# A change to a kernel

A Trainium2 kernel in Tile. Each change is traced through the code before it is run; then its result is given, and at the end why.

## The inputs

From the reference program:

~~~python
D_MODEL = 1024
BATCH = 1
SEQ = 1024
DEPTH = 2
CTX_LEN = 256
GRID_W = 64
NORM_EPS = 1e-6
D_MIX = D_MODEL
RG_WIDTH = D_MIX // 4
SSD_WIDTH = D_MIX // 4
DA_WIDTH = D_MIX - RG_WIDTH - SSD_WIDTH
RG_HEADS = 4
RG_BLOCK = RG_WIDTH // RG_HEADS
RG_CONV = 4
RG_C = 8.0
SSD_HEADDIM = 64
SSD_HEADS = SSD_WIDTH // SSD_HEADDIM
SSD_GROUPS = 2
SSD_STATE = 64
SSD_CONV = 4
SSD_CHUNK = 128
SSD_XBC = SSD_WIDTH + 2 * SSD_GROUPS * SSD_STATE
DA_HEADS = 4
DA_HEAD_DIM = DA_WIDTH // (2 * DA_HEADS)
DA_V_DIM = 2 * DA_HEAD_DIM
ROPE_BASE = 10000.0
Q_BLOCK = 128
D_FF = ((8 * D_MODEL + 3 * 256 - 1) // (3 * 256)) * 256
IN_SIZES = (RG_WIDTH, RG_WIDTH, SSD_WIDTH, SSD_XBC, 2 * SSD_HEADS, DA_WIDTH, DA_WIDTH, DA_HEADS * DA_V_DIM)
D_IN = sum(IN_SIZES)
IN_OFFSETS = tuple(int(v) for v in np.cumsum(IN_SIZES)[:-1])
kernel_name = "hybrid_rglru_ssd_diffattn_dit_block"
F32 = jnp.float32
~~~

The reference program's inputs, by name, type and shape:

~~~text
x: float32 [1, 1024, 1024]
c: float32 [1, 1024]
ctx: float32 [1, 256, 1024]
c_ctx: float32 [1024]
w_mod: float32 [2, 1024, 6144]
b_mod: float32 [2, 6144]
norm1_g: float32 [2, 1024]
w_in: float32 [2, 1024, 2824]
rg_conv_w: float32 [2, 4, 256]
rg_conv_b: float32 [2, 256]
rg_w_a: float32 [2, 2, 4, 64, 64]
rg_b_a: float32 [2, 2, 256]
rg_w_x: float32 [2, 2, 4, 64, 64]
rg_b_x: float32 [2, 2, 256]
rg_lambda: float32 [2, 2, 256]
ssd_conv_w: float32 [2, 4, 512]
ssd_conv_b: float32 [2, 512]
ssd_dt_bias: float32 [2, 2, 4]
ssd_a_log: float32 [2, 2, 4]
ssd_d: float32 [2, 4]
ssd_norm_g: float32 [2, 256]
da_lambda: float32 [2, 4, 64]
da_subln_g: float32 [2, 128]
w_out: float32 [2, 1024, 1024]
norm2_g: float32 [2, 1024]
w_gate: float32 [2, 1024, 2816]
w_up: float32 [2, 1024, 2816]
w_down: float32 [2, 2816, 1024]
final_norm_g: float32 [1024]
~~~

## The kernel

This version passes the check below. Parts that the changes do not touch are left out, as marked.

~~~python
import math
from contextlib import ExitStack
import concourse.bass as bass
import concourse.tile as tile
from concourse import mybir
from concourse._compat import with_exitstack
F32 = mybir.dt.float32
F32R = mybir.dt.float32r
AF = mybir.ActivationFunctionType
ALU = mybir.AluOpType
AX = mybir.AxisListType
P = 128
DM = 1024
KD = 8
NCX = 256
NLAT = 1024
T = NCX + NLAT
DEPTH = 2
DFF = 2816
# ... lines 20 to 25 stand in the diff
GAP = 3
LAT0 = NCX + GAP
PADW = NCX + GAP + NLAT + GAP
CVW = NCX + GAP + NLAT
SEGS = ((0, 0, 256), (256, LAT0, 512), (768, LAT0 + 512, 512))
R_BMOD, R_N1, R_N2, R_RCW, R_RCB, R_RBA, R_RBX, R_RLAM = 0, 48, 56, 64, 72, 74, 78, 82
R_SCW, R_SCB, R_SNG, R_SUB, NROW = 86, 102, 106, 108, 109
@with_exitstack
def kernel_body(ctx: ExitStack, tc: tile.TileContext, I, out, dbg=None):
    nc = tc.nc
    sy = nc.sync
# ... lines 37 to 40 left out
    const = ctx.enter_context(tc.tile_pool(name="const", bufs=1))
    wp = ctx.enter_context(tc.tile_pool(name="wp", bufs=1))
    tmp = ctx.enter_context(tc.tile_pool(name="tmp", bufs=6))
    uid = [0]
# ... lines 45 to 52 stand in the diff
        PS[0] = open_pool("ps", n, bass.MemoryType.PSUM)
    def close_banks():
        PS[0].release()
    def bank(shape):
        return PS[0].tile(shape, F32, tag="b", name=nm("b"))
    def t2k(shape, dt=F32):
        return tmp.tile(shape, dt, tag="t", name=nm("t"))
# ... lines 60 to 67 left out
    def split(hi, lo, src, lo_eng=None):
        act.copy(hi, src)
        (lo_eng or dve).tensor_tensor(lo, src, hi.bitcast(F32), ALU.subtract)
    def weave(dep, fill):
        need = 0
        for more in dep:
            need += more
            while need > 0:
                got = next(fill, None)
                if got is None:
                    break
                need -= got
    def run(gen):
        for _ in gen:
            pass
# ... lines 83 to 88 stand in the diff
            self.i = self.nd = self.ns = 0
        def add(self, parts, shape, eng=None, scale=None):
            self.specs.append((parts, shape, eng, scale))
        def dma(self):
            while self.nd < len(self.specs) and self.nd < self.ns + RAWB:
                parts, shape = self.specs[self.nd][:2]
                t = wp.tile(shape, F32, tag="raw", name=nm("wr"), bufs=RAWB)
                for dst, src in parts:
                    sy.dma_start(t if dst is None else t[dst], src)
                self.raw[self.nd] = t
                self.nd += 1
        def prepare(self, upto):
            while self.ns < min(upto, len(self.specs)):
                self.dma()
                _, shape, eng, scale = self.specs[self.ns]
                t = self.raw.pop(self.ns)
                hi = wp.tile(shape, F32R, tag="hi", name=nm("wh"), bufs=SPLB)
                lo = wp.tile(shape, F32R, tag="lo", name=nm("wl"), bufs=SPLB)
# ... lines 107 to 114 left out
        def get(self):
            self.prepare(self.i + 1)
            self.i += 1
            return self.out.pop(self.i - 1)
        def ahead(self, n=1):
            self.prepare(self.i + n)
    W = Weights()
    def cols(w, c0, n=P):
        return w[:, c0:c0 + n].rearrange("(k p) f -> p k f", p=P)
# ... lines 124 to 159 stand in the diff
    dve.memset(oh[:, 0, 0:64], 1.0)
# ... lines 161 to 215 stand in the diff
        act.activation(e, e, AF.Exp, scale=-1.0)
        dve.tensor_scalar(s, e, 2.0, None, ALU.add)
        dve.reciprocal(s, s)
        dve.tensor_tensor(s, s, e, ALU.mult)
        dve.tensor_tensor(s2, s, s, ALU.mult)
        dve.tensor_scalar(q, s2, 1.0 / 17, None, ALU.mult)
        for i in (15, 13, 11, 9, 7, 5, 3):
            dve.scalar_tensor_tensor(q, q, 1.0 / i, s2, ALU.add, ALU.mult)
# ... lines 224 to 248 stand in the diff
    cx = t2k([P, 16])
    dve.tensor_copy(cx, cps)
    cth = t2k([P, 16])
    act.activation(cth, cx, AF.Tanh, scale=0.5)
    dve.scalar_tensor_tensor(cth, cth, 1.0, cx, ALU.add, ALU.mult)
# ... lines 254 to 277 stand in the diff
        if k == 0:
            ADA[0] = PS[0].tile([P, 256], F32, tag="ada", name=nm("ada"), bufs=1)
        ps = ADA[0]
        for j in range(4):
            pe.matmul(ps[32 * j:32 * j + 32, :], cst[:, k, :], raw[:, j, :],
                      start=(k == 0), stop=(k == KD - 1), tile_position=(0, 32 * j))
# ... lines 284 to 302 left out
    def dram(shape, name):
        return tc.dram_tile(shape, F32, name=nm(name))
    def norm_add(acc, h, b, d):
        s0, n = BLK[b]
        if d == 0:
            act.activation(acc, h[:, d, s0:s0 + n], AF.Square)
        else:
# ... lines 310 to 339 stand in the diff
        return norm(h, b, lambda d: A1[l][:, v, d:d + 1], lambda d: sect(l, 0, b, d), x, acc, pl)
    def norm2(l, h, b, x, acc=None):
        v = 1 if b == "c" else 0
        return norm(h, b, lambda d: A2[l][:, v, d:d + 1], lambda d: sect(l, 3, b, d), x, acc)
    def new_x(xp, b):
        n = BLK[b][1]
        return (xp.tile([P, KD, n], F32R, tag="xh" + b, name=nm("xh")),
                xp.tile([P, KD, n], F32R, tag="xl" + b, name=nm("xl")))
    def proj(w, X, b):
        n = BLK[b][1]
        ps = bank([P, n])
# ... lines 351 to 354 left out
    def ptime(b):
        return BLK[b][1] * 24 * 0.417e-3
    def unit(X, blks, evac, done=None, ada=0):
# ... lines 358 to 366 left out
        act.activation(t, ps, AF.Tanh, scale=0.5)
        dve.scalar_tensor_tensor(dst, t, 1.0, ps, ALU.add, ALU.mult)
    for l in range(DEPTH):
        last = l == DEPTH - 1
# ... lines 371 to 386 left out
        for hd in range(4):
            wcol(w_in, C_K + hd * P, dve)
            wcol(w_in, C_Q + hd * P, None, 0.125)
        for b in ("ab" if last else "cab"):
            for d in range(KD):
                wcol(I["w_out"][l], d * P)
        for fp in range(NF // 2):
            for fi in range(2):
                wcol(I["w_gate"][l], (2 * fp + fi) * P)
                wcol(I["w_up"][l], (2 * fp + fi) * P)
# ... lines 397 to 422 stand in the diff
        half = par[l]["half"]
        ca = par[l]["ca"]
        ob = "ab" if last else "cab"
        mixD = [dram([P, T], "mix") for _ in range(8)]
        qD = [dram([P, T], "q") for _ in range(4)]
        kD = [dram([P, T], "k") for _ in range(4)]
# ... lines 429 to 438 stand in the diff
        for n_, s_ in (("raw", [P, 10, 8]), ("dt", [P, 10, 8]), ("a", [P, 10, 8]), ("ah", [P, 10, 8]), ("al", [P, 10, 8]),
# ... lines 440 to 448 stand in the diff
            pool.memset(pad[:, 2 + NCX:2 + NCX + GAP], 0.0)
            pool.memset(pad[:, PADW - 1:PADW], 0.0)
            def evac(b, ps):
                s0, n = BLK[b]
                o = 2 + (s0 if b == "c" else s0 + GAP)
# ... lines 454 to 461 left out
        RGS = {}
        def rgx_unit(ch):
            return conv_unit(lambda j: R_RCW + 2 * j + ch, R_RCB + ch, pt, lambda cv: RGS.__setitem__(("x", ch), cv), "xc")
        def rgg_unit(ch):
            G = rgt("G")
            RGS["g", ch] = G
            def evac(b, ps):
                s0, n = BLK[b]
                o = s0 if b == "c" else s0 + GAP
                act.activation(G[:, o:o + n], ps, AF.Gelu_apprx_tanh)
            return unit(X, ob, evac)
# ... lines 473 to 480 left out
        def z_unit(c2):
            def evac(b, ps):
                s0, n = BLK[b]
                zt = t2k([P, n])
                silu2(zt, ps)
                sy.dma_start(zD[:, c2, s0:s0 + n], zt)
            return unit(X, ob, evac)
        def rglru(ch):
            xc = RGS["x", ch]
            G = RGS["g", ch]
# ... lines 491 to 497 stand in the diff
                    bd[d, wi] = t
            H = []
            yield 4
            for d in range(2):
                R, IX, A, Q = rgt("R"), rgt("I"), rgt("A"), rgt("Q")
# ... lines 503 to 509 left out
                cc = 2 * d + ch
# ... lines 511 to 535 left out
        def v_half(hv):
            w4 = [W.get(), W.get()]
            n = 256 if hv else 264
            for j in range(10):
                b = "c" if j < 2 else ("a" if j < 6 else "b")
                o = j * P - BLK[b][0]
                ps = bank([P, n])
# ... lines 543 to 550 stand in the diff
                    dve.tensor_copy(dtp["raw"][:, j, :], ps[:, 256:264])
                else:
# ... lines 553 to 560 stand in the diff
        weave(rglru(0), f1 := lazy(*[(lambda c=c: xbc_unit(c)) for c in (2, 3, 0, 1)]))
# ... lines 562 to 568 stand in the diff
            def st(shape, tag, bufs=1, dt=F32, p=sp):
                return p.tile(shape, dt, tag=tag, name=nm(tag), bufs=bufs)
            dve.tensor_tensor(dtraw, dtraw, bc8[l][:, 0:1, :].to_broadcast([P, 10, 8]), ALU.add)
            softplus(dtv.rearrange("p j c -> p (j c)"), dtraw.rearrange("p j c -> p (j c)"), [P, 80])
            dve.tensor_tensor(adt, dtv, bc8[l][:, 1:2, :].to_broadcast([P, 10, 8]), ALU.mult)
            act.copy(adhr, adt)
            act.copy(adh, adhr.bitcast(F32))
# ... lines 576 to 589 stand in the diff
            pool.memset(Hent[64:128, 1, :], 0.0)
            XIN, XT, BWS, OTH = {}, {}, {}, {}
            def load_x(j):
                XIN[j] = st([P, 4, P], "xin", 4)
                sy.dma_start(XIN[j], xbcD[:, :, j * P:(j + 1) * P])
# ... lines 595 to 741 left out
        def qk_unit(hd, isq):
            dst = (qD if isq else kD)[hd]
            def evac(b, ps):
                s0, n = BLK[b]
                y = t2k([P, n])
                if b == "c":
                    act.copy(y, ps)
                else:
                    o = s0 - NCX
                    rt = t2k([P, n])
                    dve.stream_shuffle(rt, ps, [i ^ 16 for i in range(32)])
                    dve.tensor_tensor(y, ps, cosT[:, o:o + n], ALU.mult)
                    pool.tensor_tensor(rt, rt, sinT[:, o:o + n], ALU.mult)
# ... lines 755 to 761 stand in the diff
        sy.dma_start(cosT, I["k_rope"][:, 0, :])
# ... lines 763 to 806 stand in the diff
            return NCX if qb == 0 else T
# ... lines 808 to 847 stand in the diff
            if part == 0:
                HD["o", hd, qb] = bank([P, 256])
            op = HD["o", hd, qb]
# ... lines 851 to 906 stand in the diff
            s0, n = BLK[b]
            sy.dma_start(h[:, :, s0:s0 + n], hD[:, :, s0:s0 + n])
            mx = new_x(xp, b)
            for k in range(KD):
                mr = t2k([P, n])
# ... lines 912 to 914 left out
        def outproj(b, mx):
            s0, n = BLK[b]
            ACC[b] = None
            acc = None
# ... lines 919 to 929 stand in the diff
            mx = load_mix(b)
            g = outproj(b, mx)
            if pend is not None:
                next(g)
                weave(pend, g)
            run(g)
# ... lines 936 to 941 stand in the diff
                s0, n = BLK[b]
                g = proj(wg, X2, b)
                u = proj(wu, X2, b)
# ... lines 945 to 952 stand in the diff
                    adaln_step(96)
                yield 2 * ptime(b)
        def down(b, wd, acc=False):
# ... lines 956 to 972 stand in the diff
                g = gate_up(fi, ob)
                if pend is not None:
                    early = [next(g) for _ in range(len(ob) - 1)] if False else None
                    weave(pend, g_lim(g, len(ob) - 1))
                    pend = None
# ... lines 978 to 982 left out
            elif not last:
                X = {}
                for b in ob:
# ... lines 986 to 988 left out
                    run(g)
                    X[b] = new_x(xp, b)
                    if b == "c":
                        preload(LN_EXP)
                    pend = norm1(1, h, b, X[b], ACC[b])
# ... lines 994 to 999 stand in the diff
    gr = wp.tile([P, DM], F32, tag="raw", name=nm("gr"), bufs=RAWB)
    sy.dma_start(gr, I["final_norm_g"].partition_broadcast(P))
    for j in range(2, 10):
        ps2 = []
        ss = t2k([P, 4])
# ... lines 1005 to 1014 left out
        o = wp.tile([P, DM], F32, tag="hi" if j % 2 else "lo", name=nm("fo"), bufs=SPLB)
        for q in range(2):
            dve.scalar_tensor_tensor(o[:, 512 * q:512 * q + 512], ps2[q].rearrange("p a b -> p (a b)"), ss[:, 3:4],
                                     gr[:, 512 * q:512 * q + 512], ALU.mult, ALU.mult)
        sy.dma_start(out[0, (j - 2) * P:(j - 1) * P, :], o)
# ... lines 1020 to 1028 stand in the diff
def _shape_constants():
    import numpy as np
    f = np.float32
# ... lines 1032 to 1034 left out
    half = 32
# ... lines 1036 to 1043 left out
    rope = np.stack([np.concatenate([cos, cos]), np.concatenate([sin, sin])], axis=1)
# ... lines 1045 to 1063 left out
~~~

## The check

Each version is built for the chip and then run in the instruction-level simulator with its race detector on. The run must end, and the outputs must be finite and agree with the reference within bounds. A version can fail by a data race, a semaphore race, a deadlock, NaN or inf, wrong values, a read of memory that it has not written, or a refusal by the build. The simulator fills memory that was never written with NaN and refuses most reads of bytes that still belong to an earlier tile. Tile gives a tile its slot at its first write; tiles of one tag take their slots in the order in which the code first writes them, while other ready work may be reordered; a deadlock over slots is found when the kernel is built.

## Change 1, to the kernel above

~~~diff
--- before.py
+++ after.py
@@ -20,6 +20,7 @@
 NF = DFF // P
 EPS = 1e-6
 RAWB, SPLB, ADAB = 2, 3, 2
+TAILQ = 2
 BLK = {"c": (0, 256), "a": (256, 512), "b": (768, 512)}
 C_RGX, C_RGG, C_Z, C_XBC, C_DT, C_Q, C_K, C_V = 0, 256, 512, 768, 1280, 1288, 1800, 2312
 LN_EXP = "natural_log_exp_and_others"
@@ -45,8 +46,10 @@
     def nm(s):
         uid[0] += 1
         return f"{s}{uid[0]}"
-    def open_pool(name, bufs=1, space=None):
+    def open_pool(name, bufs=1, space=None, side=None):
         kw = {} if space is None else {"space": space}
+        if side is not None:
+            kw["side"] = side
         return tc.alloc_tile_pool(name=nm(name), bufs=bufs, reuse_waits="tile", **kw)
     PS = [None]
     def open_banks(n):
@@ -83,6 +86,15 @@
     def chain(*gens):
         for g in gens:
             yield from g
+    def alternate(*gens):
+        gens = list(gens)
+        while gens:
+            for g in list(gens):
+                got = next(g, None)
+                if got is None:
+                    gens.remove(g)
+                else:
+                    yield got
     class Weights:
         def __init__(self):
             self.specs, self.raw, self.out = [], {}, {}
@@ -124,36 +136,37 @@
     def preload(name):
         return tc.keep_in_program_order(act.preload_act_table_set(name))
     open_banks(7)
-    xp = open_pool("x")
-    hf = open_pool("hf")
+    hf = open_pool("hf", side="right")
     h = hf.tile([P, KD, T], F32, name=nm("h"))
+    st0 = open_pool("st0", side="right")
+    stx = open_pool("stx")
     XT0 = {}
     def load_in(i):
         src = I["ctx"][0, i * P:(i + 1) * P, :] if i < 2 else I["x"][0, (i - 2) * P:(i - 1) * P, :]
-        XT0[i] = wp.tile([P, DM], F32, tag=("hi", "lo")[i % 2], name=nm("xt"), bufs=SPLB)
+        XT0[i] = stx.tile([P, DM], F32, name=nm("xt"))
         sy.dma_start(XT0[i], src)
     def tr_in(i):
-        if i + 6 < 10:
-            load_in(i + 6)
         for q in range(2):
             ps = bank([P, 4, P])
             for j in range(4):
                 pe.transpose(ps[:, j, :], XT0[i][:, (4 * q + j) * P:(4 * q + j + 1) * P], ident)
             (dve.tensor_copy if q else act.copy)(h[:, 4 * q:4 * q + 4, i * P:(i + 1) * P], ps)
-    for i in range(4):
-        load_in(i)
+    load_in(0)
+    load_in(1)
     cr = const.tile([16, P], F32, name="cr")
+    ident = const.tile([P, P], F32, name="ident")
     act.dma_start(cr[0:8, :], I["c"].rearrange("o (k p) -> (o k) p", p=P))
     act.dma_start(cr[8:16, :], I["c_ctx"].rearrange("(k p) -> k p", p=P))
-    cm = const.tile([P, 4, P], F32, name="cm")
-    ident = const.tile([P, P], F32, name="ident")
     act.dma_start(ident, I["k_ident"])
-    act.dma_start(cm, I["k_masks"])
-    M_LE, M_GE, M_GT, M_LT = (cm[:, i, :] for i in range(4))
+    cm = const.tile([P, 2, P], F32, name="cm")
+    cm2 = t2k([P, 2, P])
+    act.dma_start(cm, I["k_masks"][:, 0:2, :])
+    act.dma_start(cm2, I["k_masks"][:, 2:4, :])
+    M_LE, M_GE = cm[:, 0, :], cm[:, 1, :]
     gtr = const.tile([P, P], F32R, name="gtr")
     ltr = const.tile([P, P], F32R, name="ltr")
     ohr = const.tile([P, 2, P], F32R, name="ohr")
-    oh = const.tile([P, 2, P], F32, name="oh")
+    oh = t2k([P, 2, P])
     ones = const.tile([P, P], F32, name="ones")
     epsc = const.tile([P, 1], F32, name="epsc")
     dve.memset(oh, 0.0)
@@ -161,55 +174,9 @@
     dve.memset(oh[:, 1, 64:128], 1.0)
     dve.memset(ones, 1.0)
     dve.memset(epsc, EPS)
-    act.copy(gtr, M_GT)
-    act.copy(ltr, M_LT)
+    act.copy(gtr, cm2[:, 0, :])
+    act.copy(ltr, cm2[:, 1, :])
     act.copy(ohr, oh)
-    prmT, bc8, dsk, nlam = [], [], [], []
-    for l in range(DEPTH):
-        pr = t2k([NROW, P])
-        def rows(r0, src):
-            n = src.shape[0]
-            act.dma_start(pr[r0:r0 + n, :], src)
-        rows(R_BMOD, I["b_mod"][l].rearrange("(r p) -> r p", p=P))
-        rows(R_N1, I["norm1_g"][l].rearrange("(r p) -> r p", p=P))
-        rows(R_N2, I["norm2_g"][l].rearrange("(r p) -> r p", p=P))
-        rows(R_RCW, I["rg_conv_w"][l].rearrange("j (r p) -> (j r) p", p=P))
-        rows(R_RCB, I["rg_conv_b"][l].rearrange("(r p) -> r p", p=P))
-        rows(R_RBA, I["rg_b_a"][l].rearrange("j (r p) -> (j r) p", p=P))
-        rows(R_RBX, I["rg_b_x"][l].rearrange("j (r p) -> (j r) p", p=P))
-        rows(R_RLAM, I["rg_lambda"][l].rearrange("j (r p) -> (j r) p", p=P))
-        rows(R_SCW, I["ssd_conv_w"][l].rearrange("j (r p) -> (j r) p", p=P))
-        rows(R_SCB, I["ssd_conv_b"][l].rearrange("(r p) -> r p", p=P))
-        rows(R_SNG, I["ssd_norm_g"][l].rearrange("(r p) -> r p", p=P))
-        rows(R_SUB, I["da_subln_g"][l].rearrange("(r p) -> r p", p=P))
-        ps = bank([P, P])
-        pe.transpose(ps[:, 0:NROW], pr, ident[0:NROW, 0:NROW])
-        t = const.tile([P, NROW], F32, name=nm("prm"))
-        dve.tensor_copy(t, ps[:, 0:NROW])
-        prmT.append(t)
-        b8 = const.tile([P, 2, 8], F32, name=nm("b8"))
-        act.dma_start(b8[:, 0, :], I["ssd_dt_bias"][l].rearrange("a h -> (a h)").partition_broadcast(P))
-        act.dma_start(b8[:, 1, :], I["ssd_a_log"][l].rearrange("a h -> (a h)").partition_broadcast(P))
-        act.activation(b8[:, 1, :], b8[:, 1, :], AF.Exp)
-        dve.tensor_scalar(b8[:, 1, :], b8[:, 1, :], -1.0, None, ALU.mult)
-        bc8.append(b8)
-        dk = const.tile([P, 2], F32, name=nm("dk"))
-        dsrc = I["ssd_d"][l].rearrange("(g h) -> h g", h=2)
-        for hh in range(2):
-            act.dma_start(dk[64 * hh:64 * hh + 64, :], dsrc[hh].partition_broadcast(64))
-        dsk.append(dk)
-        lam_init = 0.8 - 0.6 * math.exp(-0.3 * l)
-        lv = t2k([P, 4, 64])
-        act.dma_start(lv, I["da_lambda"][l].rearrange("a d -> (a d)").partition_broadcast(P).rearrange("p (a d) -> p a d", a=4))
-        lw = const.tile([P, 4], F32, name=nm("lw"))
-        pr2 = t2k([P, 2, 64])
-        dve.tensor_tensor(pr2[:, 0, :], lv[:, 0, :], lv[:, 1, :], ALU.mult)
-        dve.tensor_tensor(pr2[:, 1, :], lv[:, 2, :], lv[:, 3, :], ALU.mult)
-        dve.tensor_reduce(lw[:, 0:2], pr2, AX.X, ALU.add)
-        act.activation(lw[:, 0:2], lw[:, 0:2], AF.Exp)
-        dve.tensor_tensor(lw[:, 2:3], lw[:, 1:2], lw[:, 0:1], ALU.subtract)
-        dve.tensor_scalar(lw[:, 3:4], lw[:, 2:3], -lam_init, None, ALU.add)
-        nlam.append(lw[:, 3:4])
     def softplus(dst, x, shape):
         e, s, s2, q = (t2k(shape) for _ in range(4))
         dve.scalar_tensor_tensor(e, x, -1.0, x, ALU.mult, ALU.max)
@@ -224,25 +191,6 @@
         dve.scalar_tensor_tensor(q, q, 1.0, s, ALU.add, ALU.mult)
         dve.tensor_scalar(q, q, 2.0, None, ALU.mult)
         dve.scalar_tensor_tensor(dst, x, 0.0, q, ALU.max, ALU.add)
-    par = []
-    for l in range(DEPTH):
-        t = prmT[l]
-        d = {}
-        half = const.tile([P, NROW], F32, name=nm("hf"))
-        dve.tensor_scalar(half, t, 0.5, None, ALU.mult)
-        d["half"] = half
-        ca = const.tile([P, 2, 4], F32, name=nm("ca"))
-        nl = t2k([P, 4])
-        dve.tensor_scalar(nl, t[:, R_RLAM:R_RLAM + 4], -1.0, None, ALU.mult)
-        softplus(ca[:, 0, :], nl, [P, 4])
-        dve.tensor_scalar(ca[:, 1, :], ca[:, 0, :], 4.0, None, ALU.mult)
-        dve.tensor_scalar(ca[:, 0, :], ca[:, 0, :], -4.0, None, ALU.mult)
-        d["ca"] = ca
-        lam_init = 0.8 - 0.6 * math.exp(-0.3 * l)
-        gs = const.tile([P, 1], F32, name=nm("gs"))
-        dve.tensor_scalar(gs, t[:, R_SUB:R_SUB + 1], 1.0 - lam_init, None, ALU.mult)
-        d["gs"] = gs
-        par.append(d)
     cst = const.tile([P, KD, 32], F32, name="cst")
     cps = bank([P, 16])
     pe.transpose(cps, cr, ident[0:16, 0:16])
@@ -254,24 +202,25 @@
     dve.memset(cst, 0.0)
     for v in range(2):
         dve.tensor_scalar(cst[:, :, v:v + 1].rearrange("p k o -> p (k o)"), cth[:, 8 * v:8 * v + 8], 0.5, None, ALU.mult)
+    prmT, bc8, dsk, nlam = [], [], [], []
     modT = [const.tile([P, 2, 48], F32, name=nm("mod")) for _ in range(DEPTH)]
     A1 = [const.tile([P, 2, 8], F32, name=nm("A1")) for _ in range(DEPTH)]
     A2 = [const.tile([P, 2, 8], F32, name=nm("A2")) for _ in range(DEPTH)]
     ADA = {"dma": 0, "i": 0}
     ADA_STEPS = [(l, g, half, k) for l in range(DEPTH) for g in range(3) for half in range(2) for k in range(KD)]
-    def adaln_dma(upto):
+    def adaln_dma(upto, pl=None):
         while ADA["dma"] < min(upto, len(ADA_STEPS)):
             l, g, half, k = ADA_STEPS[ADA["dma"]]
-            t = wp.tile([P, 4, 256], F32, tag="ada", name=nm("aw"), bufs=ADAB)
+            t = (pl or wp).tile([P, 4, 256], F32, tag="ada", name=nm("aw"), bufs=12 if pl else ADAB)
             src = I["w_mod"][l][k * P:(k + 1) * P, 2048 * g:2048 * (g + 1)].rearrange("p (j n) -> p j n", j=4)
             sy.dma_start(t, src[:, :, 256 * half:256 * half + 256])
             ADA["w", ADA["dma"]] = t
             ADA["dma"] += 1
-    def adaln_step(upto):
+    def adaln_step(upto, pl=None):
         i = ADA["i"]
         if i >= upto:
             return
-        adaln_dma(i + ADAB)
+        adaln_dma(min(i + 12, 16) if pl else i + ADAB, pl)
         ADA["i"] += 1
         l, g, half, k = ADA_STEPS[i]
         raw = ADA.pop(("w", i))
@@ -310,30 +259,37 @@
             sq = t2k([P, n])
             act.activation(sq, h[:, d, s0:s0 + n], AF.Square)
             dve.tensor_tensor(acc, acc, sq, ALU.add)
-    def new_acc(b, pl=None):
-        tag = "nacc" if pl is None else "nacc" + b
-        return (pl or tmp).tile([P, BLK[b][1]], F32, tag=tag, name=nm("nacc"), bufs=1)
+    def new_acc(b):
+        return tmp.tile([P, BLK[b][1]], F32, tag="nacc", name=nm("nacc"), bufs=1)
     def norm(h, b, A, Sh, x, acc=None, pl=None):
         s0, n = BLK[b]
-        if acc is None:
-            acc = new_acc(b, pl)
-            for d in range(KD):
-                norm_add(acc, h, b, d)
-        yield 2.5
         ps = bank([P, n])
-        pe.matmul(ps, ones, acc, start=True, stop=True)
         if pl is None:
+            pe.matmul(ps, ones, acc, start=True, stop=True)
             rstd = tmp.tile([P, n], F32, tag="nrs", name=nm("nrs"), bufs=1)
         else:
-            rstd = acc
+            for d in range(KD):
+                sq = t2k([P, n])
+                act.activation(sq, h[:, d, s0:s0 + n], AF.Square)
+                pe.matmul(ps, ones, sq, start=(d == 0), stop=(d == KD - 1))
+            rstd = pl.tile([P, n], F32, name=nm("nrs"))
+            yield 0
         act.activation(rstd, ps, AF.Ln, scale=1.0 / DM, bias=epsc)
         act.activation(rstd, rstd, AF.Exp, scale=-0.5)
         yield 0
+        if callable(x):
+            x = x()
         for d in range(KD):
             t = t2k([P, n])
-            (dve if d % 3 == 1 else pool).tensor_tensor(t, h[:, d, s0:s0 + n], rstd, ALU.mult)
-            dve.tensor_scalar(t, t, A(d), Sh(d), ALU.mult, ALU.add)
-            split(x[0][:, d, :], x[1][:, d, :], t)
+            if d % 2:
+                dve.scalar_tensor_tensor(t, h[:, d, s0:s0 + n], A(d), rstd, ALU.mult, ALU.mult)
+                act.activation(x[0][:, d, :], t, AF.Identity, bias=Sh(d))
+                dve.scalar_tensor_tensor(x[1][:, d, :], t, Sh(d), x[0][:, d, :].bitcast(F32), ALU.add, ALU.subtract)
+            else:
+                pool.tensor_tensor(t, h[:, d, s0:s0 + n], rstd, ALU.mult)
+                act.activation(x[0][:, d, :], t, AF.Identity, scale=A(d), bias=Sh(d))
+                act.activation(t, t, AF.Identity, scale=A(d), bias=Sh(d))
+                dve.tensor_tensor(x[1][:, d, :], t, x[0][:, d, :].bitcast(F32), ALU.subtract)
             yield 1.2
     def norm1(l, h, b, x, acc=None, pl=None):
         v = 1 if b == "c" else 0
@@ -397,26 +353,108 @@
             for fi in range(2):
                 f = 2 * fp + fi
                 W.add([(None, I["w_down"][l][f * P:(f + 1) * P, :])], [P, DM])
-    for i in (4, 5):
+    hD = dram([P, KD, T], "hD")
+    prm_rows = [stx.tile([NROW, P], F32, name=nm("pr")) for _ in range(DEPTH)]
+    rows = ((R_BMOD, "b_mod", "(r p) -> r p"), (R_N1, "norm1_g", "(r p) -> r p"), (R_N2, "norm2_g", "(r p) -> r p"),
+            (R_RCW, "rg_conv_w", "j (r p) -> (j r) p"), (R_RCB, "rg_conv_b", "(r p) -> r p"),
+            (R_RBA, "rg_b_a", "j (r p) -> (j r) p"), (R_RBX, "rg_b_x", "j (r p) -> (j r) p"),
+            (R_RLAM, "rg_lambda", "j (r p) -> (j r) p"), (R_SCW, "ssd_conv_w", "j (r p) -> (j r) p"),
+            (R_SCB, "ssd_conv_b", "(r p) -> r p"), (R_SNG, "ssd_norm_g", "(r p) -> r p"), (R_SUB, "da_subln_g", "(r p) -> r p"))
+    small = [(l, *r) for l in range(DEPTH) for r in rows]
+    def load_row(n):
+        for _ in range(n):
+            if small:
+                l, r0, name, how = small.pop(0)
+                src = I[name][l].rearrange(how, p=P)
+                sy.dma_start(prm_rows[l][r0:r0 + src.shape[0], :], src)
+    for i in range(4):
+        adaln_dma(i + 1, stx)
+    for i in range(2, 6):
         load_in(i)
+        load_row(1)
+    for i in range(4, 12):
+        adaln_dma(i + 1, stx)
+        load_row(2)
+    def stats(b):
+        s0, n = BLK[b]
+        for i in range(s0 // P, (s0 + n) // P):
+            tr_in(i)
+        next(pend[b])
+        next(pend[b])
     preload(LN_EXP)
-    st0 = open_pool("st0")
-    X = {b: new_x(xp, b) for b in "cab"}
-    pend = {b: norm1(0, h, b, X[b], None, st0) for b in "cab"}
-    for i in range(10):
-        tr_in(i)
-        adaln_step(16)
-        if i > 3:
-            adaln_step(16)
-        if i in (1, 5, 9):
-            b = "cab"[(i - 1) // 4]
-            next(pend[b])
-            next(pend[b])
+    X = {}
+    pend = {b: norm1(0, h, b, lambda b=b: X[b], None, st0) for b in "cab"}
+    stats("c")
+    for _ in range(4):
+        adaln_step(16, stx)
+    stats("a")
+    for l in range(DEPTH):
+        ps = bank([P, P])
+        pe.transpose(ps[:, 0:NROW], prm_rows[l], ident[0:NROW, 0:NROW])
+        t = const.tile([P, NROW], F32, name=nm("prm"))
+        dve.tensor_copy(t, ps[:, 0:NROW])
+        prmT.append(t)
     while ADA["i"] < 16:
-        adaln_step(16)
-    hD = dram([P, KD, T], "hD")
+        adaln_step(16, stx)
+        if ADA["i"] == 8:
+            W.dma()
+            for i in range(6, 10):
+                load_in(i)
+                load_row(1)
+    W.ahead()
+    stats("b")
     sy.dma_start(hD, h)
-    pend = chain(pend["c"], pend["a"], pend["b"])
+    stx.release()
+    st0.release()
+    xp = open_pool("x")
+    for b in "cab":
+        X[b] = new_x(xp, b)
+    run(pend["c"])
+    run(pend["a"])
+    for l in range(DEPTH):
+        b8 = const.tile([P, 2, 8], F32, name=nm("b8"))
+        act.dma_start(b8[:, 0, :], I["ssd_dt_bias"][l].rearrange("a h -> (a h)").partition_broadcast(P))
+        act.dma_start(b8[:, 1, :], I["ssd_a_log"][l].rearrange("a h -> (a h)").partition_broadcast(P))
+        act.activation(b8[:, 1, :], b8[:, 1, :], AF.Exp)
+        dve.tensor_scalar(b8[:, 1, :], b8[:, 1, :], -1.0, None, ALU.mult)
+        bc8.append(b8)
+        dk = const.tile([P, 2], F32, name=nm("dk"))
+        dsrc = I["ssd_d"][l].rearrange("(g h) -> h g", h=2)
+        for hh in range(2):
+            act.dma_start(dk[64 * hh:64 * hh + 64, :], dsrc[hh].partition_broadcast(64))
+        dsk.append(dk)
+        lam_init = 0.8 - 0.6 * math.exp(-0.3 * l)
+        lv = t2k([P, 4, 64])
+        act.dma_start(lv, I["da_lambda"][l].rearrange("a d -> (a d)").partition_broadcast(P).rearrange("p (a d) -> p a d", a=4))
+        lw = const.tile([P, 4], F32, name=nm("lw"))
+        pr2 = t2k([P, 2, 64])
+        dve.tensor_tensor(pr2[:, 0, :], lv[:, 0, :], lv[:, 1, :], ALU.mult)
+        dve.tensor_tensor(pr2[:, 1, :], lv[:, 2, :], lv[:, 3, :], ALU.mult)
+        dve.tensor_reduce(lw[:, 0:2], pr2, AX.X, ALU.add)
+        act.activation(lw[:, 0:2], lw[:, 0:2], AF.Exp)
+        dve.tensor_tensor(lw[:, 2:3], lw[:, 1:2], lw[:, 0:1], ALU.subtract)
+        dve.tensor_scalar(lw[:, 3:4], lw[:, 2:3], -lam_init, None, ALU.add)
+        nlam.append(lw[:, 3:4])
+    par = []
+    for l in range(DEPTH):
+        t = prmT[l]
+        d = {}
+        half = const.tile([P, NROW], F32, name=nm("hf"))
+        dve.tensor_scalar(half, t, 0.5, None, ALU.mult)
+        d["half"] = half
+        ca = const.tile([P, 2, 4], F32, name=nm("ca"))
+        nl = t2k([P, 4])
+        dve.tensor_scalar(nl, t[:, R_RLAM:R_RLAM + 4], -1.0, None, ALU.mult)
+        softplus(ca[:, 0, :], nl, [P, 4])
+        dve.tensor_scalar(ca[:, 1, :], ca[:, 0, :], 4.0, None, ALU.mult)
+        dve.tensor_scalar(ca[:, 0, :], ca[:, 0, :], -4.0, None, ALU.mult)
+        d["ca"] = ca
+        lam_init = 0.8 - 0.6 * math.exp(-0.3 * l)
+        gs = const.tile([P, 1], F32, name=nm("gs"))
+        dve.tensor_scalar(gs, t[:, R_SUB:R_SUB + 1], 1.0 - lam_init, None, ALU.mult)
+        d["gs"] = gs
+        par.append(d)
+    pend = pend["b"]
     for l in range(DEPTH):
         last = l == DEPTH - 1
         pt = prmT[l]
@@ -429,10 +467,6 @@
         vD = dram([T, 512], "v")
         xbcD = dram([P, 4, T], "xbc")
         zD = dram([P, 2, T], "z")
-        run(pend)
-        if l == 0:
-            st0.release()
-        hf.release()
         dtp = {}
         ada0 = 48 if l == 0 else 0
         dtpool = open_pool("dt")
@@ -440,9 +474,9 @@
                        ("w", [P, 2, 10, 4]), ("dec", [P, 10, 4])):
             dtp[n_] = dtpool.tile(s_, F32, name=nm("dt" + n_))
         adhr = dtpool.tile([P, 10, 8], F32R, name=nm("adhr"))
-        rg = open_pool("rg")
+        rgp = [open_pool("rg0"), None]
         def rgt(tag, bufs=1, w=CVW):
-            return rg.tile([P, w], F32, tag=tag, name=nm(tag), bufs=bufs)
+            return rgp[0 if tag in ("pad", "xc", "G") else 1].tile([P, w], F32, tag=tag, name=nm(tag), bufs=bufs)
         def conv_unit(wcol, bcol, cw, then, tag="cv"):
             pad = rgt("pad", 1, PADW)
             pool.memset(pad[:, 0:2], 0.0)
@@ -491,7 +525,7 @@
             bd = {}
             for d in range(2):
                 for wi, wn in enumerate(("rg_w_a", "rg_w_x")):
-                    t = rg.tile([P, P], F32, name=nm("bd"), tag=f"bd{d}{wi}")
+                    t = rgt(f"bd{d}{wi}", 1, P)
                     pool.memset(t, 0.0)
                     for hh in range(2):
                         sy.dma_start(t[64 * hh:64 * hh + 64, 64 * hh:64 * hh + 64], I[wn][l, d, 2 * ch + hh])
@@ -543,8 +577,7 @@
                 for k in range(KD):
                     mm3(ps, X[b][0][:, k, o:o + P], X[b][1][:, k, o:o + P],
                         w4[k // 4][0][:, k % 4, :], w4[k // 4][1][:, k % 4, :], k == 0, k == KD - 1)
-                if j in (2, 5):
-                    W.ahead(j // 3 + 1)
+                W.ahead()
                 vt = t2k([P, 256])
                 act.copy(vt, ps[:, 0:256])
                 if hv == 0:
@@ -553,8 +586,11 @@
                     adaln_step(ada0)
                 sy.dma_start(vD[j * P:(j + 1) * P, 256 * hv:256 * hv + 256], vt)
                 yield 2.65
-        run(rgx_unit(0))
-        run(rgg_unit(0))
+        u = alternate(rgx_unit(0), rgg_unit(0))
+        weave(pend, g_lim(u, 4))
+        run(u)
+        hf.release()
+        rgp[1] = open_pool("rg1")
         def lazy(*fs):
             for f in fs:
                 yield from f()
@@ -562,7 +598,7 @@
         run(f1)
         run(rgx_unit(1))
         run(rgg_unit(1))
-        weave(rglru(1), f2 := lazy(lambda: v_half(0), lambda: z_unit(0)))
+        weave(rglru(1), f2 := lazy(lambda: v_half(0), lambda: z_unit(0), lambda: z_unit(1)))
         run(f2)
         dtraw, dtv, adt, adh, adl, wdt, dec = (dtp[k] for k in ("raw", "dt", "a", "ah", "al", "w", "dec"))
         def ssd(sp):
@@ -576,14 +612,14 @@
             dve.tensor_tensor(adl, adt, adh, ALU.subtract)
             yield 5
             pw = bank([P, 2, 10, 4])
-            pe.matmul(pw[:, 0], M_GT, adt[:, :, 0:4], start=True, stop=True)
-            pe.matmul(pw[:, 1], M_LT, adt[:, :, 4:8], start=True, stop=True)
+            pe.matmul(pw[:, 0], gtr.bitcast(F32), adt[:, :, 0:4], start=True, stop=True)
+            pe.matmul(pw[:, 1], ltr.bitcast(F32), adt[:, :, 4:8], start=True, stop=True)
             act.activation(wdt, pw, AF.Exp)
             for d in range(2):
                 dve.tensor_tensor(wdt[:, d], wdt[:, d], dtv[:, :, 4 * d:4 * d + 4], ALU.mult)
             pd = bank([P, 10, 4])
-            pe.matmul(pd, oh[:, 0, :], adt[:, :, 0:4], start=True, stop=False)
-            pe.matmul(pd, oh[:, 1, :], adt[:, :, 4:8], start=False, stop=True)
+            pe.matmul(pd, ohr.bitcast(F32)[:, 0, :], adt[:, :, 0:4], start=True, stop=False)
+            pe.matmul(pd, ohr.bitcast(F32)[:, 1, :], adt[:, :, 4:8], start=False, stop=True)
             act.activation(dec, pd, AF.Exp)
             Hent = st([P, 10, 256], "He")
             pool.memset(Hent[0:64, 0, :], 0.0)
@@ -755,7 +791,8 @@
                     dve.tensor_tensor(y, y, rt, ALU.add)
                 sy.dma_start(dst[:, s0:s0 + n], y)
             yield from unit(X, "ab" if (isq and last) else "cab", evac, None, ada0)
-        rg.release()
+        rgp[1].release()
+        rgp[0].release()
         rope = open_pool("rope")
         cosT = rope.tile([P, NLAT], F32, name=nm("cos"))
         sinT = rope.tile([P, NLAT], F32, name=nm("sin"))
@@ -763,44 +800,45 @@
         sy.dma_start(sinT, I["k_rope"][:, 1, :])
         sp = open_pool("ssd")
         preload(LN_EXP)
-        f3 = lazy(lambda: z_unit(1), lambda: v_half(1), *[(lambda a=a, q=q: qk_unit(a, q)) for a in range(4) for q in (False, True)])
+        qk_units = [(lambda a=a, q=q: qk_unit(a, q)) for a in range(4) for q in (False, True)]
+        f3 = lazy(lambda: v_half(1), *qk_units[:-TAILQ])
         weave(ssd(sp), f3)
         run(f3)
         sp.release()
-        rope.release()
-        dtpool.release()
-        xp.release()
-        close_banks()
-        at = open_pool("att")
-        sps = open_pool("sps", 2, bass.MemoryType.PSUM)
-        open_banks(2)
-        def att(shape, tag, bufs=1, dt=F32):
-            return at.tile(shape, dt, tag=tag, name=nm(tag), bufs=bufs)
+        at0 = open_pool("att0", side="right")
+        AT = {}
+        def att(shape, tag, bufs=1, dt=F32, pl=None):
+            return (pl or AT[1]).tile(shape, dt, tag=tag, name=nm(tag), bufs=bufs)
+        AT[0] = at0
         HD = {}
         def prep(hd):
             q0 = NCX if last else 0
             def load_k():
-                kr = att([P, 2, T], "raw")
+                kr = att([P, 2, T], "raw", pl=at0)
                 src = kD[hd].rearrange("(c p) t -> p c t", p=64)
                 sy.dma_start(kr[0:64], src)
                 sy.dma_start(kr[64:128], src)
-                HD[hd] = dict(kr=kr, kh=att([P, 2, T], "kh", 2, F32R), kl=att([P, 2, T], "kl", 2, F32R))
+                HD[hd] = dict(kr=kr, kh=att([P, 2, T], "kh", 1, F32R, AT[hd % 2]), kl=att([P, 2, T], "kl", 1, F32R, AT[hd % 2]))
             def split_k(c):
                 split(HD[hd]["kh"][:, c, :], HD[hd]["kl"][:, c, :], HD[hd]["kr"][:, c, :], pool)
             def load_q():
-                qr = att([P, 2, T], "raw")
+                qr = att([P, 2, T], "raw", pl=at0)
                 src = qD[hd][:, q0:T].rearrange("(c p) t -> p c t", p=64)
                 sy.dma_start(qr[0:64, :, q0:T], src)
                 sy.dma_start(qr[64:128, :, q0:T], src)
-                vt = att([P, 10, P], "v", 2)
+                vt = att([P, 10, P], "v", 1, F32, AT[hd % 2])
                 sy.dma_start(vt, vD[:, hd * P:(hd + 1) * P].rearrange("(j p) d -> p j d", p=P))
-                HD[hd].update(qr=qr, vt=vt, qs=att([P, 2, T], "qs", 2, F32R))
+                HD[hd].update(qr=qr, vt=vt, qs=att([P, 2, T], "qs", 1, F32R, AT[hd % 2]))
             def split_q(c):
                 qr, qs = HD[hd]["qr"], HD[hd]["qs"]
                 act.copy(qs[:, c, q0:T], qr[:, c, q0:T])
                 pool.tensor_tensor(qs[64:128, c, q0:T], qr[64:128, c, q0:T], qs[64:128, c, q0:T].bitcast(F32), ALU.subtract)
             return [load_k, lambda: split_k(0), lambda: split_k(1), load_q, lambda: split_q(0), lambda: split_q(1)]
-        units = [(hd, qb, qt) for hd in range(4) for qb in range(1 if last else 0, 5) for qt in range(2)]
+        units = []
+        for hd in range(4):
+            units += [(hd, qb, qt) for qb in range(1, 5) for qt in range(2)]
+            if not last:
+                units.append((hd, 0, 1))
         per = len(units) // 4
         U = {}
         def nkey(qb):
@@ -808,40 +846,55 @@
         def qk(i, c):
             hd, qb, qt = units[i]
             D = HD[hd]
-            tq = qb * 256 + qt * P
             nk = nkey(qb)
-            s = sps.tile([P, nk], F32, tag="s", name=nm("s"))
-            for k0 in range(0, nk, 512):
-                n = min(512, nk - k0)
-                pe.matmul(s[:, k0:k0 + n], D["qs"][:, c, tq:tq + P], D["kh"][:, c, k0:k0 + n], start=True, stop=False)
-                pe.matmul(s[:, k0:k0 + n], D["qs"][:, c, tq:tq + P], D["kl"][:, c, k0:k0 + n], start=False, stop=True)
             if c == 0:
-                U[i] = dict(m=att([P, 2], "m", 3), l=att([P, 2], "l", 3), p=[])
+                U[i] = dict(m=att([P, 4], "m", 3), l=att([P, 4], "l", 3), p=[])
             u = U[i]
-            dve.tensor_reduce(u["m"][:, c:c + 1], s, AX.X, ALU.max, negate=True)
-            p = att([P, nk], "p", 6)
-            act.activation(p, s, AF.Exp, bias=u["m"][:, c:c + 1], accum_out=u["l"][:, c:c + 1])
-            u["p"].append(p)
+            if qb == 0:
+                if c == 1:
+                    return
+                parts = [(t, cc, t * P) for t in range(2) for cc in range(2)]
+            else:
+                parts = [(qt, c, qb * 256 + qt * P)]
+            n = len(parts)
+            s = sps.tile([P, n, nk], F32, tag="s", name=nm("s"))
+            for a, (_, cc, tq) in enumerate(parts):
+                for k0 in range(0, nk, 512):
+                    w = min(512, nk - k0)
+                    pe.matmul(s[:, a, k0:k0 + w], D["qs"][:, cc, tq:tq + P], D["kh"][:, cc, k0:k0 + w], start=True, stop=False)
+                    pe.matmul(s[:, a, k0:k0 + w], D["qs"][:, cc, tq:tq + P], D["kl"][:, cc, k0:k0 + w], start=False, stop=True)
+            dve.tensor_reduce(u["m"][:, c:c + n], s, AX.X, ALU.max, negate=True)
+            pt_ = {cc: att([P, n // 2 * nk if n > 1 else nk], *(("p1", 3) if cc else ("p0", 4))) for cc in {cc for _, cc, _ in parts}}
+            for a, (_, cc, _) in enumerate(parts):
+                p = pt_[cc][:, a // 2 * nk:(a // 2 + 1) * nk]
+                act.activation(p, s[:, a, :], AF.Exp, bias=u["m"][:, c + a:c + a + 1], accum_out=u["l"][:, c + a:c + a + 1])
+                u["p"].append(p)
+        def weigh(i):
+            u = U[i]
+            n = len(u["p"])
+            dve.reciprocal(u["l"][:, 0:n], u["l"][:, 0:n])
+            for a in range(1, n, 2):
+                p = u["p"][a]
+                pool.tensor_scalar(p, p, u["l"][:, a:a + 1], nlam[l], ALU.mult, ALU.mult)
         def combine(i):
             u = U[i]
-            p0, p1 = u["p"]
-            dve.reciprocal(u["l"], u["l"])
-            dve.tensor_tensor(u["l"][:, 1:2], u["l"][:, 1:2], nlam[l], ALU.mult)
-            pool.tensor_scalar(p1, p1, u["l"][:, 1:2], 1.0, ALU.mult, ALU.mult)
-            dve.scalar_tensor_tensor(p0, p0, u["l"][:, 0:1], p1, ALU.mult, ALU.add)
+            for a in range(0, len(u["p"]), 2):
+                p0, p1 = u["p"][a:a + 2]
+                dve.scalar_tensor_tensor(p0, p0, u["l"][:, a:a + 1], p1, ALU.mult, ALU.add)
         def trans(i, g):
             hd, qb, qt = units[i]
             nch = nkey(qb) // P
             j0, j1 = 4 * g, min(4 * g + 4, nch)
             if j0 >= nch:
                 return
-            if qt == 0 and g == 0:
+            if (qt == 0 or qb == 0) and g == 0:
                 HD["w", hd, qb] = att([P, 10, 256], "wT", 2)
             wT = HD["w", hd, qb]
-            ps = bank([P, j1 - j0, P])
-            for j in range(j0, j1):
-                pe.transpose(ps[:, j - j0, :], U[i]["p"][0][:, j * P:(j + 1) * P], ident)
-            (dve.tensor_copy if g == 2 else act.copy)(wT[:, j0:j1, qt * P:(qt + 1) * P], ps)
+            for t, p in zip((0, 1) if qb == 0 else (qt,), U[i]["p"][0::2]):
+                ps = bank([P, j1 - j0, P])
+                for j in range(j0, j1):
+                    pe.transpose(ps[:, j - j0, :], p[:, j * P:(j + 1) * P], ident)
+                (dve.tensor_copy if g == 2 else act.copy)(wT[:, j0:j1, t * P:(t + 1) * P], ps)
         def pv(i, part):
             hd, qb, _ = units[i]
             nch = nkey(qb) // P
@@ -851,56 +904,84 @@
             for j in range(nch // 2 * part, nch // 2 * (part + 1)):
                 pe.matmul(op, HD[hd]["vt"][:, j, :], HD["w", hd, qb][:, j, :], start=(j == 0), stop=(j == nch - 1))
             if part == 1:
-                o = t2k([P, 256])
+                o = att([P, 256], "o", 3)
                 dve.tensor_copy(o, op)
-                sq = t2k([P, 256])
+                HD["o", hd, qb] = o
+        def subln(i, part):
+            hd, qb, _ = units[i]
+            o = HD["o", hd, qb]
+            if part == 0:
+                sq = att([P, 256], "sq", 2)
                 pool.tensor_tensor(sq, o, o, ALU.mult)
-                HD["o", hd, qb] = (o, sq)
-        def subln(i):
-            hd, qb, _ = units[i]
-            o, sq = HD["o", hd, qb]
-            sp_ = bank([P, 256])
-            pe.matmul(sp_, ones, sq, start=True, stop=True)
-            rs = t2k([P, 256])
-            act.activation(rs, sp_, AF.Ln, scale=1.0 / P, bias=epsc)
-            act.activation(rs, rs, AF.Exp, scale=-0.5)
+                HD["s", hd, qb] = sq
+                return
+            if part == 1:
+                sp_ = bank([P, 256])
+                pe.matmul(sp_, ones, HD["s", hd, qb], start=True, stop=True)
+                rs = att([P, 256], "rs", 2)
+                act.activation(rs, sp_, AF.Ln, scale=1.0 / P, bias=epsc)
+                act.activation(rs, rs, AF.Exp, scale=-0.5)
+                HD["r", hd, qb] = rs
+                return
+            rs = HD["r", hd, qb]
             dve.scalar_tensor_tensor(o, o, par[l]["gs"], rs, ALU.mult, ALU.mult)
             sy.dma_start(mixD[4 + hd][:, qb * 256:(qb + 1) * 256], o)
-        for f in prep(0):
+        todo = prep(0)
+        for _ in lazy(*qk_units[-TAILQ:]):
+            if todo:
+                todo.pop(0)()
+        for f in todo:
             f()
+        rope.release()
+        dtpool.release()
+        xp.release()
+        close_banks()
+        AT[1] = open_pool("att1")
+        sps = open_pool("sps", 2, bass.MemoryType.PSUM)
+        open_banks(2)
+        preload(LN_EXP)
         todo = []
         nu = len(units)
-        for s in range(nu + 5):
+        def isu(i):
+            return 0 <= i < nu
+        def second(i):
+            return isu(i) and units[i][2] == 1
+        for s in range(nu + 7):
             if s < nu and s % per == 0 and units[s][0] < 3:
                 todo = prep(units[s][0] + 1)
-            isu = lambda i: 0 <= i < nu
-            second = lambda i: isu(i) and units[i][2] == 1
-            if second(s - 4):
-                subln(s - 4)
-            if isu(s - 2):
-                trans(s - 2, 0)
+            if isu(s - 3):
+                trans(s - 3, 0)
+            if isu(s - 1):
+                weigh(s - 1)
+            if second(s - 5):
+                subln(s - 5, 0)
             if isu(s):
                 qk(s, 0)
-            if isu(s - 1):
-                combine(s - 1)
             if isu(s - 2):
-                trans(s - 2, 1)
-            if second(s - 3):
-                pv(s - 3, 0)
+                combine(s - 2)
+            if isu(s - 3):
+                trans(s - 3, 1)
+            if second(s - 4):
+                pv(s - 4, 0)
             if isu(s):
                 qk(s, 1)
-            if isu(s - 2):
-                trans(s - 2, 2)
-            if second(s - 3):
-                pv(s - 3, 1)
+            if isu(s - 3):
+                trans(s - 3, 2)
+            if second(s - 4):
+                pv(s - 4, 1)
+            if second(s - 5):
+                subln(s - 5, 1)
+            if second(s - 6):
+                subln(s - 6, 2)
             if todo:
                 todo.pop(0)()
-        at.release()
+        AT[1].release()
+        at0.release()
         close_banks()
         sps.release()
         open_banks(7)
         xp = open_pool("x")
-        hf = open_pool("hf")
+        hf = open_pool("hf", side="right")
         h = hf.tile([P, KD, T], F32, name=nm("h"))
         ACC = {}
         def load_mix(b):
@@ -919,11 +1000,11 @@
             for d in range(KD):
                 w = W.get()
                 ps = proj(w, mx, b)
+                yield ptime(b)
                 dve.scalar_tensor_tensor(h[:, d, s0:s0 + n], ps, sect(l, 2, b, d), h[:, d, s0:s0 + n], ALU.mult, ALU.add)
                 if acc is None:
                     acc = ACC[b] = new_acc(b)
                 norm_add(acc, h, b, d)
-                yield ptime(b)
         X2 = {}
         pend = None
         for b in ob:
@@ -936,6 +1017,7 @@
             X2[b] = new_x(xp, b)
             pend = norm2(l, h, b, X2[b], ACC[b])
         hid = {}
+        hp = open_pool("hid", side="right")
         def gate_up(fi, blks):
             wg, wu = W.get(), W.get()
             for b in blks:
@@ -945,8 +1027,8 @@
                 s = t2k([P, n])
                 silu2(s, g)
                 dve.scalar_tensor_tensor(s, s, 0.5, u, ALU.mult, ALU.mult)
-                hh = hf.tile([P, n], F32R, tag=f"hh{fi}{b}", name=nm("hh"))
-                hl = hf.tile([P, n], F32R, tag=f"hl{fi}{b}", name=nm("hl"))
+                hh = hp.tile([P, n], F32R, tag=f"hh{fi}{b}", name=nm("hh"))
+                hl = hp.tile([P, n], F32R, tag=f"hl{fi}{b}", name=nm("hl"))
                 split(hh, hl, s)
                 hid[fi, b] = (hh, hl)
                 if not last:
@@ -956,17 +1038,17 @@
             s0, n = BLK[b]
             for d in range(KD):
                 ps = bank([P, n])
-                if d in (2, 5):
-                    W.ahead(d // 3 + 1)
+                if d == 2:
+                    W.ahead()
                 for fi in range(2):
                     mm3(ps, wd[fi][0][:, d * P:(d + 1) * P], wd[fi][1][:, d * P:(d + 1) * P],
                         hid[fi, b][0], hid[fi, b][1], fi == 0, fi == 1)
+                yield ptime(b) / 4
                 dve.scalar_tensor_tensor(h[:, d, s0:s0 + n], ps, sect(l, 5, b, d), h[:, d, s0:s0 + n], ALU.mult, ALU.add)
                 if acc:
                     if d == 0:
                         ACC[b] = new_acc(b)
                     norm_add(ACC[b], h, b, d)
-                yield ptime(b) / 4
         for fp in range(NF // 2):
             end = fp == NF // 2 - 1
             for fi in range(2):
@@ -994,6 +1076,7 @@
             else:
                 for b in ob:
                     run(down(b, wd))
+        hp.release()
         if not last:
             hD = dram([P, KD, T], "hD")
             sy.dma_start(hD, h)
@@ -1020,9 +1103,23 @@
     hf.release()
     xp.release()
     close_banks()
+    in_order(tc, ())
+def in_order(tc, engines):
+    info = mybir.DependencyInfo(mybir.DependencyClass.NoSync, mybir.DependencyReason.DATA)
+    prev = {}
+    for i in list(tc.nc.cur_bb.bb.instructions):
+        e = str(i.engine).split(".")[-1]
+        if e not in engines or "Tile" in type(i).__name__:
+            continue
+        if e in prev:
+            tc.add_manual_dep(i, prev[e], info, reason="program order")
+        prev[e] = i.name
 def g_lim(g, n):
     for _ in range(n):
-        yield next(g)
+        got = next(g, None)
+        if got is None:
+            return
+        yield got
 _INS = ['x', 'c', 'ctx', 'c_ctx', 'w_mod', 'b_mod', 'norm1_g', 'w_in', 'rg_conv_w', 'rg_conv_b', 'rg_w_a', 'rg_b_a',
         'rg_w_x', 'rg_b_x', 'rg_lambda', 'ssd_conv_w', 'ssd_conv_b', 'ssd_dt_bias', 'ssd_a_log', 'ssd_d',
         'ssd_norm_g', 'da_lambda', 'da_subln_g', 'w_out', 'norm2_g', 'w_gate', 'w_up', 'w_down', 'final_norm_g']
~~~

### Trace

1. Hunks in order.
- `TAILQ`, the `side` argument, `alternate`: helpers.
- Start-up: `h` moves to a right-side pool. `st0` moves to the right side and `stx` (left) is new. `XT0` moves from `wp` tags to `stx`. `cm` halves; `cm2` and `oh` become `t2k` tiles.
- The per-layer parameter block is deleted here and rebuilt later. `adaln_dma`/`adaln_step` take a pool `pl` with 12 buffers.
- `norm`: with `pl`, statistics accumulate in PSUM by matmuls. `x` may be callable. The split is done by ACT and DVE.
- New start-up schedule: `prm_rows`, `small`, `load_row`, `stats`, the transposes into `prmT`, then `xp`, `b8`, `par`.
- `rg` splits into `rg0`/`rg1`; `pend` is woven with `alternate`; `W.ahead` moves.
- SSD reads `gtr`, `ltr`, `ohr` bitcast. `z_unit(1)` moves earlier.
- Attention: pools `att0`/`att1`, tags `p0`, `p1`, `o`, `sq`, `rs`, context queries merged, a longer pipeline.
- `outproj`/`down` yields move. `hp` is new. `in_order` is called with no engines. `g_lim` tolerates an exhausted generator.

2. `t2k` constants. `cm2` and `oh` take two of the six `t` slots and are last read by `act.copy(gtr, ...)`, `act.copy(ltr, ...)` and `act.copy(ohr, oh)`. SSD now reads `gtr.bitcast(F32)`, `ltr.bitcast(F32)` and `ohr.bitcast(F32)`, which live in `const`. No printed line reads `oh` or `M_GT` after that.

3. Ada buffers. `for i in range(4): adaln_dma(i + 1, stx)` fills 0..3, and `range(4, 12)` fills 4..11: twelve slots. Step 0 asks for `min(0 + 12, 16)`, so nothing new. Step 1 asks for 13, and load 12 reuses the slot of load 0, whose matmuls were traced by step 0. Step 4 asks for 16, and step 15 uses the last. Later steps call without `pl`, begin at index 16 in `wp`, and find `ADA["dma"] == 16`. The counts meet.

4. Input tiles. `load_in(0)`, `load_in(1)`, then `range(2, 6)`. `stats("c")` transposes 0 and 1, `stats("a")` 2 to 5. Tiles 6 to 9 are loaded inside the `while` when `ADA["i"] == 8`, before `stats("b")`. The counter starts the loop at 4 and passes 8 exactly once. Each `XT0` tile has a unique name, so none waits on another.

5. Do the parameter rows get the same care? The old code wrote all twelve pieces with `rows(...)` before each transpose. The new `rows` tuple has twelve entries: `b_mod`, `norm1_g`, `norm2_g`, `rg_conv_w`, `rg_conv_b`, `rg_b_a`, `rg_b_x`, `rg_lambda`, `ssd_conv_w`, `ssd_conv_b`, `ssd_norm_g`, `da_subln_g`. So `small` has 24 entries, layer 0 first.
- `for i in range(2, 6): ... load_row(1)` pops 4.
- `for i in range(4, 12): ... load_row(2)` pops 16, making 20.
- The remaining four go in `for i in range(6, 10): load_in(i); load_row(1)`, inside `while ADA["i"] < 16`.

6. Where does the reading loop stand? `pe.transpose(ps[:, 0:NROW], prm_rows[l], ident[0:NROW, 0:NROW])` is traced after `stats("a")` and before that `while`. At that point 20 pieces are issued: all 12 of layer 0 and 8 of layer 1, through `R_RLAM`. `R_RLAM` is 82 and holds 4 rows, so `prm_rows[1]` is written on partitions 0 to 85.

Partitions 86 to 108 (`R_SCW`, `R_SCB`, `R_SNG`, `R_SUB`) have no earlier writer. The transpose for `l = 1` reads all 109 partitions.

7. Can another line close it? `load_row` is called only at those three places. `stats` calls `tr_in` and `next(pend[b])`, which read `XT0` and write `h`, `t2k` tiles, the `st0` tile `rstd` and PSUM. The four `adaln_step(16, stx)` calls before it load only `w_mod`. No printed memset touches `prm_rows`.

Could the scheduler put the late DMAs first? They write bytes that an earlier traced transpose reads, so the recorded dependency is write-after-read, holding them behind it. Could stale bytes of a previous tile be there? `stx` is the first tenant after `const`, `wp` and `tmp` on its side, so these bytes are unwritten and hold NaN.

Nor is the damage limited to the 23 rows in principle: the Trainium skill says a PE transpose is a matmul with identity as one operand. At the least, columns 86 to 108 of `prmT[1]` are bad, and layer 1's SSD convolution, gain and `par[1]["gs"]` depend on them. The finding stands: a read of never-written memory.

8. Order of parameters otherwise. The layer-0 `prmT` is appended when `ADA["i"]` is 4; the first half ends at step 7. The finishing lines of `adaln_step` are left out, but a read of `prmT[0]` there would find it.

9. The weave in layer 1. `rgg_unit` uses `ob`, "ab" in the last layer, so if `rgx_unit` covers "cab" a fourth pull in `g_lim(u, 4)` would be `rgg` on block b, ahead of norm b. The norm yields 0 and eight times 1.2. With `ptime` 2.56 for c and 5.12 for a, pulls occur at the first 1.2 (rgx c), the third (rgg a) and the seventh (rgx a): three pulls. Block b is not reached, if `unit` yields once per block; its lines are left out.

10. Space in attention. `att0`: raw, kh, kl, qs at 10240 and v 5120, 46080. `att1`: 35840 for kh, kl, qs, v; p 7 x 5120 = 35840; wT 20480; o, sq, rs 7168; m and l about 192; sum 99520. `wp` is 8 x 4224 + 2 x 4096 = 41984 and the visible `tmp` 16384. `const` is about 8864. Total 212832, against about 208 KiB. It fits on printed tags.

11. Pools. Right side: `hf`, `st0`; `st0.release()` precedes `hf.release()`. Left: `stx` leaves before `xp` opens. `rope`, `dtpool`, `xp` leave in reverse opening order, as do `rgp[1]` and `rgp[0]`. `hp` goes before `hf`.

12. Attention indices. For `qb == 0`, `parts` gives (t, cc) pairs in order 00, 01, 10, 11; `m` and `l` have four columns, and `u["p"][0::2]` are the c = 0 parts. `weigh` runs at s - 1, `combine` at s - 2, `trans` at s - 3: consistent. `pool.tensor_scalar` reads SBUF only.

13. Weighing. The finding of steps 5 to 7 holds on every schedule and comes in the start-up, before any later hazard. It could also be reported as NaN, but the cause met first is the transpose reading 23 partitions with no writer. The forecast is failure by an unwritten read.

Verdict before the run: it reads memory that it has not written, or goes out of bounds (chance of passing: 4 in 100).

### Result

The version produced NaN or inf.

~~~text
NonfiniteError: b76_334 has 2944 nan elements, 21.100917431192663%
~~~

## Trying a fix

Steps 5 to 7 found it. The 2944 NaN elements of `b76_334` are 23 columns by 128 partitions, out of 109 by 128, hence 21.1009%: the transpose of `prm_rows[1]`. All 24 pieces are to be issued before it, since its loop also makes `prmT[0]`, which is likely needed by the step at index 7.

~~~diff
--- before.py
+++ after.py
@@ -375,5 +375,5 @@
     for i in range(4, 12):
         adaln_dma(i + 1, stx)
-        load_row(2)
+        load_row(3)
     def stats(b):
         s0, n = BLK[b]
@@ -401,5 +401,4 @@
             for i in range(6, 10):
                 load_in(i)
-                load_row(1)
     W.ahead()
     stats("b")
~~~

Four pieces, then eight calls of up to three, exhaust the 24 entries before either transpose; `if small` stops the surplus. Both tiles then have all 109 rows written, and no space is added. A second fault may be uncovered: `rstd` tiles of `st0` are read after `st0.release()`. The build accepted it. Left-out lines and the tight space leave some doubt. Chance of passing: 83 in 100.

The patched version passed the check.

The pass confirms that the unwritten rows were the only fault the check met; the patched version was not run on a chip. The patch cures it: both transposes follow all 24 loads. It gives up the late slot of the last four row loads, which now come before the later `w_mod` loads. `load_row(2)` beside `load_in(i)` in `range(2, 6)` would also make 24. The early `st0.release()` stayed in and did not fail the check.

## Why change 1 failed

The rule comes from the check's description: memory that was never written holds NaN. A transpose that reads a whole tile, and whose result is then read whole, therefore needs a writer for each of its rows, traced before it. The old kernel wrote all twelve pieces with `rows(...)` directly before each transpose, which protected both layers.

A chip would be harmed: the late loads never reach `prmT[1]`, so layer 1's SSD convolution, its norm gain and `par[1]["gs"]` would use whatever bytes SBUF held. This version was not run on a chip.

The trace in hindsight. The forecast was right, and steps 5 to 7 decided it. The message reports the same fault by its NaN, in the transpose's output `b76_334`, a form that step 13 allowed.

Step 7 is false in "Nor is the damage limited to the 23 rows in principle": in this run the NaN stayed in exactly those rows turned into columns.

Step 8 rested on the left-out end of `adaln_step`, step 9 on the left-out body of `unit`, and step 2's last reader check on printed lines only. The first run ended on its NaN and left those doubts open. The patched version keeps these lines and passed, so none of them fails the check.

Step 11 looked at the order of the releases alone. It missed that `rstd`, a tile of `st0`, is still read by `run(pend["c"])`, `run(pend["a"])` and the later weave after `st0.release()`.

To carry over. When one load loop is cut into counted pieces spread over a start-up schedule, add up the pieces issued before the first reader and compare with the rows that reader takes, for the last layer as well as the first.
